# Running both retention head pairs, with the pooling mix between them, after the u projection

A Trainium2 kernel in raw Bass, reviewed for correctness before it was run.

## The reference

~~~python
import math
import jax, jax.numpy as jnp
from jax import lax
import numpy as np
D_MODEL = 1024
BATCH = 1
SEQ = 512
DEPTH = 2
RET_HEADS = 4
RET_QK_DIM = 128
RET_V_DIM = 256
RET_QK_W = RET_HEADS * RET_QK_DIM
RET_V_W = RET_HEADS * RET_V_DIM
RET_CHUNK = 128
ROPE_BASE = 10000.0
POOL_WINDOWS = (2, 4, 8, 16)
POOL_GROUPS = 4
POOL_GROUP_DIM = D_MODEL // 8
POOL_W = POOL_GROUPS * POOL_GROUP_DIM
N_BRANCH = 2
IN_W = 2 * RET_QK_W + 2 * RET_V_W + POOL_W + N_BRANCH * D_MODEL
IN_SPLITS = (RET_QK_W, 2 * RET_QK_W, 2 * RET_QK_W + RET_V_W, 2 * RET_QK_W + 2 * RET_V_W,
             2 * RET_QK_W + 2 * RET_V_W + POOL_W, 2 * RET_QK_W + 2 * RET_V_W + POOL_W + D_MODEL)
N_EXPERTS = 16
N_GROUPS = 4
EXPERTS_PER_GROUP = N_EXPERTS // N_GROUPS
TOP_K = 2
D_EXPERT = D_MODEL // 2
MOE_BLOCK = 256
EPS = 1e-6
kernel_name = "hybrid_retention_pool_grouped_moe_adaln"
def rmsnorm(x, g):
    xf = x.astype(jnp.float32)
    y = xf * lax.rsqrt(jnp.mean(xf * xf, axis=-1, keepdims=True) + EPS)
    return y.astype(x.dtype) * g
def modulate(h, shift, scale):
    return h * (1.0 + scale[:, None, :]) + shift[:, None, :]
def rotary(t, pos):
    d = t.shape[-1]
    freqs = ROPE_BASE ** (-jnp.arange(0, d, 2, dtype=jnp.float32) / d)
    ang = pos[:, None] * freqs[None, :]
    cos = jnp.cos(ang).astype(t.dtype)
    sin = jnp.sin(ang).astype(t.dtype)
    t1, t2 = t[..., : d // 2], t[..., d // 2:]
    return jnp.concatenate([t1 * cos - t2 * sin, t1 * sin + t2 * cos], axis=-1)
def retention_chunkwise(q, k, v):
    b, h, s, dk = q.shape
    dv = v.shape[-1]
    c = RET_CHUNK
    n = s // c
    dt = q.dtype
    log_gamma = jnp.log(1.0 - 2.0 ** (-5.0 - jnp.arange(h, dtype=jnp.float32)))
    idx = jnp.arange(c, dtype=jnp.float32)
    rel = idx[:, None] - idx[None, :]
    causal = rel >= 0
    decay_in = jnp.where(causal[None], jnp.exp(log_gamma[:, None, None] * jnp.where(causal, rel, 0.0)[None]), 0.0)
    xi = jnp.exp(log_gamma[:, None] * (idx[None, :] + 1.0))
    zeta = jnp.exp(log_gamma[:, None] * (c - 1.0 - idx[None, :]))
    gamma_c = jnp.exp(log_gamma * c).astype(dt)
    qc = q.reshape(b, h, n, c, dk)
    kc = k.reshape(b, h, n, c, dk)
    vc = v.reshape(b, h, n, c, dv)
    scores = jnp.einsum('bhncd,bhnmd->bhncm', qc, kc) * decay_in[None, :, None].astype(dt)
    y_inner = jnp.einsum('bhncm,bhnme->bhnce', scores, vc)
    kv = jnp.einsum('bhnmd,bhnme->nbhde', kc * zeta[None, :, None, :, None].astype(dt), vc)
    def step(state, kv_n):
        return state * gamma_c[None, :, None, None] + kv_n, state
    _, prev = lax.scan(step, jnp.zeros((b, h, dk, dv), dt), kv)
    y_cross = jnp.einsum('bhncd,nbhde->bhnce', qc * xi[None, :, None, :, None].astype(dt), prev)
    return (y_inner + y_cross).reshape(b, h, s, dv)
def head_norm(y):
    yf = y.astype(jnp.float32)
    return (yf * lax.rsqrt(jnp.mean(yf * yf, axis=-1, keepdims=True) + EPS)).astype(y.dtype)
def multiscale_pool(u, pool_w, pool_scale):
    b, s, _ = u.shape
    ug = u.reshape(b, s, POOL_GROUPS, POOL_GROUP_DIM)
    cs = jnp.cumsum(ug.astype(jnp.float32), axis=1)
    cs = jnp.pad(cs, ((0, 0), (1, 0), (0, 0), (0, 0)))
    t = jnp.arange(s)
    win = jnp.array(POOL_WINDOWS, dtype=jnp.int32)
    lo = jnp.maximum(t[:, None] + 1 - win[None, :], 0)
    gidx = jnp.arange(POOL_GROUPS)[None, :]
    window_sum = cs[:, 1:] - cs[:, lo, gidx]
    count = jnp.minimum(t[:, None] + 1, win[None, :]).astype(jnp.float32)
    mix = (window_sum / count[None, :, :, None] - ug.astype(jnp.float32)).astype(u.dtype)
    y = jnp.einsum('bsgc,gcd->bsgd', mix, pool_w).reshape(b, s, POOL_W)
    return y * pool_scale
def mixer(h, w_in, w_ret_o, pool_w, pool_scale, w_pool_o, w_out):
    b, s, _ = h.shape
    proj = h @ w_in
    q, k, v, g, u, a_ret, a_pool = jnp.split(proj, IN_SPLITS, axis=-1)
    def heads(t, d):
        return t.reshape(b, s, RET_HEADS, d).transpose(0, 2, 1, 3)
    pos = jnp.arange(s, dtype=jnp.float32)
    qh = rotary(heads(q, RET_QK_DIM), pos)
    kh = rotary(heads(k, RET_QK_DIM), pos) * (RET_QK_DIM ** -0.5)
    y = retention_chunkwise(qh, kh, heads(v, RET_V_DIM))
    y = head_norm(y).transpose(0, 2, 1, 3).reshape(b, s, RET_V_W)
    y_ret = (jax.nn.silu(g) * y) @ w_ret_o
    y_pool = multiscale_pool(u, pool_w, pool_scale) @ w_pool_o
    merged = jax.nn.sigmoid(a_ret) * y_ret + jax.nn.sigmoid(a_pool) * y_pool
    return merged @ w_out
def route(hf, w_router, b_router):
    t = hf.shape[0]
    logits = (hf @ w_router).astype(jnp.float32) + b_router.astype(jnp.float32)
    probs = jax.nn.softmax(logits, axis=-1)
    grouped = probs.reshape(t, N_GROUPS, EXPERTS_PER_GROUP)
    group_score = lax.top_k(grouped, TOP_K)[0].sum(-1)
    sel_group = jnp.argmax(group_score, axis=-1)
    in_group = jnp.take_along_axis(grouped, sel_group[:, None, None], axis=1)[:, 0]
    top_p, top_local = lax.top_k(in_group, TOP_K)
    expert_idx = sel_group[:, None] * EXPERTS_PER_GROUP + top_local
    weights = top_p / jnp.sum(top_p, axis=-1, keepdims=True)
    return expert_idx, weights
def moe(h, w_router, b_router, w_gate, w_up, w_down):
    b, s, d = h.shape
    t = b * s
    hf = h.reshape(t, d)
    expert_idx, weights = route(hf, w_router, b_router)
    a = t * TOP_K
    e_flat = expert_idx.reshape(a)
    tok_flat = jnp.arange(a, dtype=jnp.int32) // TOP_K
    w_flat = weights.reshape(a)
    order = jnp.argsort(e_flat)
    e_sorted = e_flat[order]
    counts = jnp.bincount(e_flat, length=N_EXPERTS)
    padded = ((counts + MOE_BLOCK - 1) // MOE_BLOCK) * MOE_BLOCK
    start = jnp.cumsum(counts) - counts
    pad_end = jnp.cumsum(padded)
    pad_start = pad_end - padded
    dest = pad_start[e_sorted] + (jnp.arange(a) - start[e_sorted])
    n_slots = a + N_EXPERTS * MOE_BLOCK
    n_blocks = n_slots // MOE_BLOCK
    slot_tok = jnp.zeros((n_slots,), jnp.int32).at[dest].set(tok_flat[order])
    slot_w = jnp.zeros((n_slots,), jnp.float32).at[dest].set(w_flat[order])
    block_e = jnp.minimum(jnp.searchsorted(pad_end, jnp.arange(n_blocks) * MOE_BLOCK, side='right'), N_EXPERTS - 1)
    xb = hf[slot_tok].reshape(n_blocks, MOE_BLOCK, d)
    def expert_block(args):
        xblk, e = args
        return (jax.nn.silu(xblk @ w_gate[e]) * (xblk @ w_up[e])) @ w_down[e]
    yb = lax.map(expert_block, (xb, block_e))
    y_slots = yb.reshape(n_slots, d) * slot_w[:, None].astype(yb.dtype)
    return jax.ops.segment_sum(y_slots, slot_tok, num_segments=t).reshape(b, s, d)
def setup_inputs(seed: int = 0) -> dict:
    key = jax.random.key(seed)
    ks = jax.random.split(key, 20)
    f32 = jnp.float32
    nrm = lambda k, shape, sc: jax.random.normal(k, shape, f32) * sc
    return {
        "x": nrm(ks[0], (BATCH, SEQ, D_MODEL), 1.0),
        "c": nrm(ks[1], (BATCH, D_MODEL), 1.0),
        "w_ada": nrm(ks[2], (DEPTH, D_MODEL, 6 * D_MODEL), 0.5 * D_MODEL ** -0.5),
        "b_ada": nrm(ks[3], (DEPTH, 6 * D_MODEL), 0.02),
        "norm1_g": 1.0 + nrm(ks[4], (DEPTH, D_MODEL), 0.02),
        "norm2_g": 1.0 + nrm(ks[5], (DEPTH, D_MODEL), 0.02),
        "w_in": nrm(ks[6], (DEPTH, D_MODEL, IN_W), D_MODEL ** -0.5),
        "w_ret_o": nrm(ks[7], (DEPTH, RET_V_W, D_MODEL), RET_V_W ** -0.5),
        "pool_w": nrm(ks[8], (DEPTH, POOL_GROUPS, POOL_GROUP_DIM, POOL_GROUP_DIM), POOL_GROUP_DIM ** -0.5),
        "pool_scale": 1.0 + nrm(ks[9], (DEPTH, POOL_W), 0.1),
        "w_pool_o": nrm(ks[10], (DEPTH, POOL_W, D_MODEL), POOL_W ** -0.5),
        "w_out": nrm(ks[11], (DEPTH, D_MODEL, D_MODEL), D_MODEL ** -0.5),
        "w_router": nrm(ks[12], (D_MODEL, N_EXPERTS), D_MODEL ** -0.5),
        "b_router": nrm(ks[13], (N_EXPERTS,), 0.01),
        "w_e_gate": nrm(ks[14], (DEPTH, N_EXPERTS, D_MODEL, D_EXPERT), D_MODEL ** -0.5),
        "w_e_up": nrm(ks[15], (DEPTH, N_EXPERTS, D_MODEL, D_EXPERT), D_MODEL ** -0.5),
        "w_e_down": nrm(ks[16], (DEPTH, N_EXPERTS, D_EXPERT, D_MODEL), D_EXPERT ** -0.5),
        "final_g": 1.0 + nrm(ks[17], (D_MODEL,), 0.02),
    }
def reference(x, c, w_ada, b_ada, norm1_g, norm2_g, w_in, w_ret_o, pool_w, pool_scale, w_pool_o, w_out,
              w_router, b_router, w_e_gate, w_e_up, w_e_down, final_g):
    cond = jax.nn.silu(c)
    for l in range(DEPTH):
        mod = cond @ w_ada[l] + b_ada[l]
        sh1, sc1, g1, sh2, sc2, g2 = jnp.split(mod, 6, axis=-1)
        h = modulate(rmsnorm(x, norm1_g[l]), sh1, sc1)
        x = x + g1[:, None, :] * mixer(h, w_in[l], w_ret_o[l], pool_w[l], pool_scale[l], w_pool_o[l], w_out[l])
        h = modulate(rmsnorm(x, norm2_g[l]), sh2, sc2)
        x = x + g2[:, None, :] * moe(h, w_router, b_router, w_e_gate[l], w_e_up[l], w_e_down[l])
    return rmsnorm(x, final_g)
_drawn_inputs = setup_inputs
def setup_inputs(seed=0):
    import zlib
    import numpy as np
    out = dict(_drawn_inputs(seed))
    spreads = {}
    factors = {}
    for name, (base, spread) in spreads.items():
        noise = np.random.default_rng([zlib.crc32(name.encode()), seed]).standard_normal(out[name].shape)
        drawn = base * np.exp(spread * noise) if base else spread * noise
        out[name] = __import__('jax').numpy.asarray(drawn.astype(out[name].dtype))
    for name, factor in factors.items():
        out[name] = (out[name] * factor).astype(out[name].dtype)
    return out
~~~

## The kernel before

This version passed the check below.

Parts that the change does not touch are left out, as marked.

~~~python
from contextlib import ExitStack
import numpy as np
import concourse.bass as bass
from concourse import mybir
F32 = mybir.dt.float32
F32R = mybir.dt.float32r
I32 = mybir.dt.int32
ALU = mybir.AluOpType
ACT = mybir.ActivationFunctionType
AX = mybir.AxisListType.X
P = 128
D = 1024
T = 512
DEPTH = 2
NT = T // P
HEADS = 4
DK = 128
DV = 256
WINDOWS = (2, 4, 8, 16)
NE = 16
NG = 4
EPS = 1e-6
CAP = 128
LEVELS = T // CAP
NOV = 2 * T // CAP - 1
NSLOT = (NE + NOV) * CAP
GROUPS = [("q", 4), ("k", 4), ("v0", 4), ("v1", 4), ("u", 4), ("g0", 4), ("g1", 4), ("ap0", 4), ("P0", 2),
          ("ap1", 4), ("P1", 2), ("ar0", 4), ("R0", 4), ("ar1", 4), ("R1", 4), ("O0", 4), ("O1", 4)]
NAMES = [g for g, _ in GROUPS]
W_IN_COLUMN = {"q": 0, "k": 1, "v0": 2, "v1": 3, "g0": 4, "g1": 5, "u": 6, "ar0": 7, "ar1": 8, "ap0": 9, "ap1": 10}
FIRST = {g: sum(n for _, n in GROUPS[:i]) for i, (g, _) in enumerate(GROUPS)}
LAST = {g: FIRST[g] + n - 1 for g, n in GROUPS}
NGROUP = len(GROUPS)
MIX = sum(n for _, n in GROUPS)
EXP = 12
PROD = MIX + EXP * NE
NADA = 12
ADA_PIECES = 4
RAW_SLOTS = 8
W_SLOTS = 4
PRE = 4 * ADA_PIECES
RAW_MIX = MIX + NADA * ADA_PIECES
RAW = RAW_MIX + EXP * NE
PIECES = PRE + DEPTH * RAW
AHEAD = 8
LANDS = 16 * (RAW - AHEAD) // RAW_SLOTS
def layer_stream():
    out = [("w", q) for q in range(W_SLOTS)]
    for q in range(MIX):
        ends = [i for i, g in enumerate(NAMES) if LAST[g] == q]
        if ends and ends[0] < NADA:
            out += [("ada", ends[0], j) for j in range(ADA_PIECES)]
# ... lines 53 to 55 left out
STREAM = layer_stream()
RAW_OF_W = {s[1]: r for r, s in enumerate(STREAM) if s[0] == "w"}
RAW_OF_ADA = {s[1:]: r for r, s in enumerate(STREAM) if s[0] == "ada"}
UNIT_LIST = [("h1", 8), ("q", 4), ("k", 4), ("mix", 4), ("y", 8), ("pw", 4), ("m0", 4), ("m1", 4), ("h2", 8)]
UNITS = dict(UNIT_LIST)
UNIT0 = {name: sum(n for _, n in UNIT_LIST[:i]) for i, (name, _) in enumerate(UNIT_LIST)}
NUNIT = sum(UNITS.values())
SPLIT_LIST = [u for u in UNIT_LIST if u[0] not in ("q", "k", "mix")]
SPLIT0 = {name: sum(n for _, n in SPLIT_LIST[:i]) for i, (name, _) in enumerate(SPLIT_LIST)}
NSPLIT = sum(n for _, n in SPLIT_LIST)
CONST_WIDTH = [("ident", P), ("causal", P), ("before", P), ("ones", P), ("iota", P), ("diag", 4 * P),
               ("diag0", 64), ("off", 64), ("xi", 4), ("vscale", 4), ("tokid", 4), ("rev16", 16), ("rev4", 4),
               ("ecap", 16), ("blockid", NOV), ("eid", 16), ("eps", 1), ("wr", 8 * NE), ("br", NE)]
CONST_AT = {}
NCONST = 0
# ... lines 71 to 73 left out
GAMMA = [1.0 - 2.0 ** (-5.0 - h) for h in range(HEADS)]
GAMMA_C = [g ** P for g in GAMMA]
def constants():
# ... lines 77 to 85 left out
    put("iota", np.tile(i, (P, 1)))
# ... lines 87 to 101 left out
    put("rev16", np.tile(16 - np.arange(16), (P, 1)))
    put("rev4", np.tile(4 - np.arange(4), (P, 1)))
    put("ecap", np.tile(CAP * np.arange(16), (P, 1)))
    put("blockid", np.tile(np.arange(NOV), (P, 1)))
    put("eid", np.tile(np.arange(16), (P, 1)))
# ... lines 107 to 114 left out
def build(nc, w, x_in, c_in, consts, rotary, ada_rows, pool_w, pool_scale, final_g, out):
    mod = nc.dram_tensor("mod_rows", (4 + DEPTH * NADA, 512), F32, kind="Internal").ap()
    x_state = nc.dram_tensor("x_state", (P, NT * D), F32, kind="Internal").ap()
    h_rows = nc.dram_tensor("h_rows", (T, D), F32, kind="Internal").ap()
    y_rows = nc.dram_tensor("y_rows", (NSLOT, D), F32, kind="Internal").ap()
    with ExitStack() as ctx:
        def sem(name):
            return ctx.enter_context(nc.semaphore(name))
        at = (nc.sbuf_base + 63) // 64 * 64
        def region(kib):
            nonlocal at
            at += int(kib * 1024)
            return at - int(kib * 1024)
        def sb(name, shape, dtype, offset):
            return nc.alloc_sbuf_tensor_at(name, shape, dtype, offset=offset)
# ... lines 130 to 135 left out
        A = region(32)
# ... lines 137 to 157 left out
        B = region(16)
# ... lines 159 to 164 left out
        C = region(16)
# ... lines 166 to 241 left out
        ps = ctx.enter_context(nc.psum_tensor("ps", [P, 8, 512], F32))
# ... lines 243 to 248 left out
        acc_ready = sem("acc_ready")
        acc_free = sem("acc_free")
        unit_ready = sem("unit_ready")
        unit_hi = sem("unit_hi")
# ... lines 253 to 263 left out
        kv_ready = sem("kv_ready")
        kv_used = sem("kv_used")
        state_ready = sem("state_ready")
        y_ready = sem("y_ready")
        y_read = sem("y_read")
        y_std_ready = sem("y_std_ready")
        gate_sig = sem("gate_sig")
# ... lines 271 to 321 left out
        def w_done(l, q):
            return l * PROD + (q + 1 + W_SLOTS)
        def acc_value(l, g, t):
            return l * (4 * NGROUP) + (4 * g + t + 1 + 4)
        def unit_value(l, name, n):
            return l * NUNIT + (UNIT0[name] + n + 1)
        OV_STEPS = 22
        FILLS = 16 * -(-NOV * CAP // T)
# ... lines 330 to 358 left out
        def expert_piece(first, n, r):
            return ahead[:, n - RAW_SLOTS] if first and n >= RAW_SLOTS else raw[:, r % RAW_SLOTS]
        @block.scalar
        def _(act):
# ... lines 363 to 378 left out
            def unit_hi_half(l, name, n, dst, scale=1.0):
                act.wait_ge(unit_ready, unit_value(l, name, n))
                bank = 4 + (UNIT0[name] + n) % 2
                act.activation(dst, ps[:, bank].rearrange("p (a b) -> p a b", a=4) if len(dst.shape) == 3 else ps[:, bank],
                               ACT.Copy, scale=scale).then_inc(unit_hi, 1)
            def transposed_hi(l, name, dst, tiles, quads):
# ... lines 385 to 392 left out
            def retention_head(l, h):
                for n in range(3):
                    i = 3 * h + n
                    act.wait_ge(kv_used, l * 12 + (i + 1 + 2))
                    act.activation(state[:, n], kv_sum[:, n], ACT.Copy, scale=GAMMA_C[h]).then_inc(state_ready, 1)
                for n in range(NT):
                    act.wait_ge(y_read, l * 16 + (4 * h + n + 1 + 2))
                    act.activation(y_sq[:], y[:, n, h * DV:(h + 1) * DV], ACT.Square,
                                   accum_out=y_ss[:, 4 * h + n:4 * h + n + 1])
                    act.drain()
            def retention_pair(l, h0):
                retention_head(l, h0)
                retention_head(l, h0 + 1)
            def head_deviations(l, pair):
                act.activation(y_std[:, 8 * pair:8 * pair + 8], y_ss[:, 8 * pair:8 * pair + 8], ACT.Sqrt,
                               bias=k("eps"), scale=1.0 / DV).then_inc(y_std_ready, 1)
            def acc_wait(l, g, t):
                if t < 3:
                    act.wait_ge(acc_ready, l * (3 * NGROUP) + (3 * g + t + 1))
                else:
                    act.wait_ge(w_used, w_done(l, LAST[NAMES[g]]))
            def read_group(l, g):
                name = NAMES[g]
                for t in range(NT):
                    if name in ("v0", "v1"):
                        half = int(name[1])
                        acc_wait(l, g, t)
                        for j in range(2):
                            h = 2 * half + j
                            last = act.activation(y[:, t, h * DV:(h + 1) * DV], ps[:, t, j * DV:(j + 1) * DV],
                                                  ACT.Copy, scale=k("vscale")[:, h:h + 1])
                        last.then_inc(acc_free, 1)
                    elif name == "u":
                        if t == 0:
                            act.wait_ge(x_saved, l * 16 + 16)
                        acc_wait(l, g, t)
                        act.activation(u[:, t], ps[:, t], ACT.Copy).then_inc(acc_free, 1)
                    elif name in ("g0", "g1"):
                        acc_wait(l, g, t)
                        act.wait_ge(gated, l * 8 + (4 * int(name[1]) + t + 1))
                        act.activation(tmp[:, t % 2], ps[:, t], ACT.Sigmoid).then_inc(gate_sig, 1)
                    elif name in ("ap0", "ap1"):
                        acc_wait(l, g, t)
                        act.activation(merged[:, int(name[2]), t], ps[:, t], ACT.Sigmoid).then_inc(acc_free, 1)
                    elif name in ("ar0", "ar1"):
                        acc_wait(l, g, t)
                        if name == "ar1":
                            act.wait_ge(merged_add, l * 8 + (t + 1))
                        act.activation(sig_ret[:, t], ps[:, t], ACT.Sigmoid).then_inc(acc_free, 1)
            def misc(l, name):
                if name == "u":
                    retention_pair(l, 0)
                    head_deviations(l, 0)
                elif name == "g0":
                    retention_pair(l, 2)
                    head_deviations(l, 1)
                elif name == "ap0":
                    transposed_hi(l, "y", yT_hi, range(NT), range(2))
                    for g in range(4):
                        unit_hi_half(l, "pw", g, ypT_hi[:, g], scale=pscale[:, g:g + 1])
                elif name == "ar1":
                    transposed_hi(l, "m0", hT_hi, range(NT), [0])
                elif name == "R1":
                    transposed_hi(l, "m1", hT_hi, range(NT), [1])
            def expert(l, e, odd, first=False, last=False):
                E = l * NE + e
                q0 = l * PROD + e * EXP
                def hi_e(n):
                    r = 12 * odd + n
                    if first and n >= RAW_SLOTS:
                        act.wait_ge(ahead_landed[(n - RAW_SLOTS) // 4], l * 16 + 16)
                    else:
                        base = l * LANDS + (e - odd) * (16 * EXP // RAW_SLOTS)
                        turn = (PRE + RAW_MIX + r) // RAW_SLOTS + (1 if first else 0)
                        act.wait_ge(landed[r % RAW_SLOTS], base + 16 * turn)
                    act.wait_ge(w_used, q0 + (MIX + n + 1))
                    act.activation(w_hi[:, n % W_SLOTS], expert_piece(first, n, r), ACT.Copy).then_inc(w_hi_ready, 1)
                def sig(half):
                    act.wait_ge(w_used, q0 + (MIX + 4 * half + 4 + W_SLOTS))
                    act.activation(tmp[:, half, 0:256], ps[:, half, 0:256], ACT.Sigmoid).then_inc(act_sig, 1)
                def hidT(half):
                    act.wait_ge(hidT_ready, E * 2 + (half + 1))
                    act.activation(hidT_hi[:, 256 * half:256 * half + 256], ps[:, 6 + half, 0:256],
                                   ACT.Copy).then_inc(hidT_hi_ready, 1)
                hi_e(4)
                hi_e(5)
                sig(0)
                hi_e(6)
                hi_e(7)
                hidT(0)
                hi_e(8)
                hi_e(9)
                sig(1)
                hi_e(10)
# ... lines 487 to 501 left out
            with act.Fori(0, DEPTH) as l:
# ... lines 503 to 507 left out
                for q in range(MIX):
                    for g in range(NGROUP):
                        if LAST[NAMES[g]] == q:
                            read_group(l, g)
                            misc(l, NAMES[g])
                    if q + W_SLOTS < MIX:
                        hi(l, q + W_SLOTS, RAW_OF_W[q + W_SLOTS])
# ... lines 515 to 555 left out
        def _(v):
            v.sem_inc(raw_used, RAW_SLOTS)
            v.sem_inc(y_copied, 1)
            v.sem_inc(acc_free, 4)
            v.sem_inc(unit_free, 2)
            v.sem_inc(kv_used, 2)
            v.sem_inc(y_read, 2)
            v.sem_inc(gated, 2)
            v.wait_ge(wr_hi_ready, 1)
# ... lines 565 to 574 left out
            def ada_products(wait_piece, slot0, acc):
                for j in range(ADA_PIECES):
                    wait_piece(j)
                    for i in range(2):
                        piece = raw[:, (slot0 + j) % RAW_SLOTS, 512 * i:512 * i + 512]
                        c = cond[:, 2 * j + i:2 * j + i + 1]
                        if j == 0 and i == 0:
                            one = v.tensor_scalar(ada_acc[:, acc], piece, c, None, ALU.mult)
                        else:
                            one = v.scalar_tensor_tensor(ada_acc[:, acc], piece, c, ada_acc[:, acc], ALU.mult, ALU.add)
                        if i == 1:
# ... lines 586 to 632 left out
            def acc_wait(l, g, t):
                if t < 3:
                    v.wait_ge(acc_ready, l * (3 * NGROUP) + (3 * g + t + 1))
                else:
                    v.wait_ge(w_used, w_done(l, LAST[NAMES[g]]))
            def read_group(l, g):
                name = NAMES[g]
                for t in range(NT):
                    if name in ("q", "k"):
                        dst = (q_rot if name == "q" else k_rot)[:, t]
                        if name == "q" and t == 0:
                            v.wait_ge(rope_landed, l * 16 + 16)
# ... lines 645 to 651 left out
                        v.tensor_tensor(b4[:, :, 64:128], a4[:, :, 0:64], sin[:, :, 64:128].broadcast_to([P, HEADS, 64]),
                                        ALU.mult).then_inc(acc_free, 1)
                        v.drain()
                        v.tensor_tensor(dst, dst, tmp[:, t % 2], ALU.add).then_inc(rot_done, 1)
                    elif name in ("g0", "g1"):
                        pair = int(name[1])
                        acc_wait(l, g, t)
                        v.wait_ge(gate_sig, l * 8 + (4 * pair + t + 1))
                        v.tensor_tensor(tmp[:, t % 2], tmp[:, t % 2], ps[:, t], ALU.mult).then_inc(acc_free, 1)
                        v.drain()
                        for j in range(2):
# ... lines 663 to 666 left out
                        one.then_inc(gated, 1)
                    elif name in ("P0", "P1"):
                        acc_wait(l, g, t)
                        v.wait_ge(acc_free, acc_value(l, g - 1, t))
                        m = merged[:, int(name[1]), t]
                        v.tensor_tensor(m, m, ps[:, t], ALU.mult).then_inc(acc_free, 1)
                    elif name in ("R0", "R1"):
                        acc_wait(l, g, t)
                        v.wait_ge(acc_free, acc_value(l, g - 1, t))
                        m = merged[:, int(name[1]), t]
                        v.tensor_tensor(sig_ret[:, t], sig_ret[:, t], ps[:, t], ALU.mult).then_inc(acc_free, 1)
                        v.drain()
                        v.tensor_tensor(m, m, sig_ret[:, t], ALU.add).then_inc(merged_add, 1)
            def read_output(l, half, t):
# ... lines 681 to 684 left out
                cols = slice(512 * half, 512 * half + 512)
                v.tensor_tensor(tmp[:, t % 2], ps[:, t], gate_row[:, cols], ALU.mult).then_inc(acc_free, 1)
                v.drain()
                v.tensor_tensor(x[:, t, cols], x[:, t, cols], tmp[:, t % 2], ALU.add).then_inc(x_added, 1)
            def retention_pair(l, h0):
                def mask(h):
                    v.wait_ge(score_ready, l * HEADS + (h + 1))
# ... lines 692 to 694 left out
                def kv(h):
                    for n in range(3):
                        i = 3 * h + n
                        if n != 1:
                            v.wait_ge(kv_ready, l * 8 + (2 * h + n // 2 + 1))
                        v.wait_ge(state_ready, l * 12 + (i + 1))
                        if n == 0:
                            v.tensor_copy(kv_sum[:, 0], ps[:, 6, 0:DV]).then_inc(kv_used, 1)
                        else:
                            src = ps[:, 6, DV:2 * DV] if n == 1 else ps[:, 0, 0:DV]
                            v.scalar_tensor_tensor(kv_sum[:, n], kv_sum[:, n - 1], GAMMA_C[h], src, ALU.mult,
                                                   ALU.add).then_inc(kv_used, 1)
                        v.drain()
                def y_tiles(h, part, bank):
                    v.wait_ge(y_ready, l * 8 + (2 * h + part + 1))
                    for n in (2 * part, 2 * part + 1):
                        v.tensor_scalar(y[:, n, h * DV:(h + 1) * DV], ps[:, bank, DV * (n % 2):DV * (n % 2) + DV],
                                        k("xi")[:, h:h + 1], None, ALU.mult).then_inc(y_read, 1)
                mask(h0)
                kv(h0)
                mask(h0 + 1)
                y_tiles(h0, 0, 1)
                y_tiles(h0, 1, 2)
                kv(h0 + 1)
                y_tiles(h0 + 1, 0, 3)
                y_tiles(h0 + 1, 1, 1)
            def head_scales(l, pair):
                v.wait_ge(y_std_ready, l * 2 + (pair + 1))
                v.reciprocal(y_rs[:, 8 * pair:8 * pair + 8], y_std[:, 8 * pair:8 * pair + 8])
                v.drain()
            def misc(l, name):
                if name == "v0":
                    for which, dst in (("q", qT), ("k", kT)):
                        for t in range(NT):
                            v.wait_ge(unit_ready, unit_value(l, which, t))
                            v.tensor_copy(dst[:, :, t * P:(t + 1) * P],
                                          ps[:, 4 + (UNIT0[which] + t) % 2].rearrange("p (a b) -> p a b", a=HEADS)
                                          ).then_inc(unit_free, 1)
                elif name == "u":
                    retention_pair(l, 0)
                    head_scales(l, 0)
                elif name == "g0":
                    for g in range(4):
                        v.wait_ge(unit_ready, unit_value(l, "mix", g))
                        v.tensor_copy(mixT[:, g], ps[:, 4 + (UNIT0["mix"] + g) % 2]).then_inc(unit_free, 1)
                    retention_pair(l, 2)
                    head_scales(l, 1)
                elif name == "ap0":
                    for t in range(NT):
                        for j in range(2):
                            unit_lo_half(l, "y", 2 * t + j, yT_hi, yT_lo, t, j)
                    for g in range(4):
                        v.wait_ge(unit_hi, l * NSPLIT + (SPLIT0["pw"] + g + 1))
                        v.scalar_tensor_tensor(ypT_lo[:, g], ps[:, 4 + (UNIT0["pw"] + g) % 2], pscale[:, g:g + 1],
                                               ypT_hi[:, g], ALU.mult, ALU.subtract).then_inc(unit_free, 1)
                elif name == "ar1":
                    for t in range(NT):
                        unit_lo_half(l, "m0", t, hT_hi, hT_lo, t, 0)
                elif name == "R1":
                    for t in range(NT):
                        unit_lo_half(l, "m1", t, hT_hi, hT_lo, t, 1)
            def ada_step(l, g):
                if 1 <= g <= NADA:
                    a = g - 1
                    v.wait_ge(mod_stored[(a + 1) % 2], l * (8 * NADA) + 16 * ((3 + a) // 2 + 1))
                    ada_finish(l * NADA + (4 + a), a in (4, 5, 10, 11))
                if g < NADA:
                    r0 = RAW_OF_ADA[(g, 0)]
                    ada_products(lambda j: v.wait_ge(landed[(r0 + j) % RAW_SLOTS], land_value(l, r0 + j)), r0, g % 2)
            def route_tokens(l):
                lg3 = lg[:].rearrange("p (t e) -> p t e", e=NE)
                pr3 = probs[:].rearrange("p (t e) -> p t e", e=NE)
                pr4 = probs[:].rearrange("p (s e) -> p s e", e=4)
                rt3 = rt[:].rearrange("p (t e) -> p t e", e=NE)
                rt4 = rt[:].rearrange("p (s e) -> p s e", e=4)
                s43 = s4[:].rearrange("p (t g) -> p t g", g=NG)
                s4b3 = s4b[:].rearrange("p (t g) -> p t g", g=NG)
                pairs3 = pairs[:].rearrange("p (a b) -> p a b", b=6)
                pos3 = pos[:].rearrange("p (t e) -> p t e", e=NE)
                ch3 = chosen[:].rearrange("p (t e) -> p t e", e=NE)
                hots = [hot1[:].rearrange("p (t e) -> p t e", e=NE), hot2[:].rearrange("p (t e) -> p t e", e=NE)]
                def wide(a, n=NE):
                    return a.unsqueeze(2).broadcast_to([P, NT, n])
                def tt(dst, a, b, op):
                    one = v.tensor_tensor(dst, a, b, op)
                    v.drain()
# ... lines 781 to 897 left out
            def expert(l, e, odd, first=False, last=False):
                E = l * NE + e
# ... lines 900 to 944 left out
            with v.Fori(0, DEPTH) as l:
# ... lines 946 to 950 left out
                for q in range(LAST["O0"] + 1):
                    for g in range(NGROUP - 1):
                        if LAST[NAMES[g]] == q:
                            read_group(l, g)
                            if NAMES[g] == "O0":
                                for t in range(NT):
                                    read_output(l, 0, t)
                            misc(l, NAMES[g])
                            ada_step(l, g)
                    lo(l, q + W_SLOTS, RAW_OF_W[q + W_SLOTS])
# ... lines 961 to 1021 left out
                    v.scalar_tensor_tensor(x[:, t], y_pair[:, t, 0], wts[:, t:t + 1], x[:, t], ALU.mult, ALU.add)
                    v.drain()
                    v.scalar_tensor_tensor(x[:, t], y_pair[:, t, 1], wts[:, 4 + t:5 + t], x[:, t], ALU.mult,
                                           ALU.add).then_inc(x_final, 1)
            v.wait_ge(norm_rows, DEPTH * 64 + 48)
            for t in range(NT):
                inverse_deviation(DEPTH * 8, t)
                v.scalar_tensor_tensor(x[:, t], x[:, t], x_rs[:, t:t + 1], scale_row[:], ALU.mult,
                                       ALU.mult).then_inc(norm_done, 1)
        @block.tensor
        def _(pe):
            pe.sem_inc(w_used, W_SLOTS)
            pe.sem_inc(xgT_ready, 2)
            pe.wait_ge(consts_landed, 16)
            def three_passes(dst, a_hi, a_lo, b_hi, b_lo, start, stop):
                pe.matmul(dst, a_lo, b_hi, start=start, stop=False)
                pe.matmul(dst, a_hi, b_lo, start=False, stop=False)
                return pe.matmul(dst, a_hi, b_hi, start=False, stop=stop)
            def product(l, g, j, t):
                name, n = GROUPS[g]
                left_hi, left_lo = {"P": (ypT_hi, ypT_lo), "R": (yT_hi, yT_lo)}.get(name[0], (hT_hi, hT_lo))
                q = FIRST[name] + j
                s = q % W_SLOTS
                if t == 0:
                    pe.wait_ge(raw_used, raw_value(l, RAW_OF_W[q]))
                if j == 0:
                    pe.wait_ge(acc_free, l * (4 * NGROUP) + (4 * g + t + 1))
                for i in range(2):
                    cols = slice(t * P, (t + 1) * P)
                    w_cols = slice(512 * i, 512 * i + 512)
                    mm = three_passes(ps[:, t], left_hi[:, 2 * j + i, cols], left_lo[:, 2 * j + i, cols],
                                      w_hi[:, s, w_cols], w_lo[:, s, w_cols],
                                      j == 0 and i == 0, j == n - 1 and i == 1)
                if j == n - 1 and t < NT - 1:
                    mm.then_inc(acc_ready, 1)
                if t == NT - 1:
                    mm.then_inc(w_used, 1)
            def group(l, g):
                name, n = GROUPS[g]
                if name in ("g0", "g1"):
                    h0 = 2 * int(name[1])
                    pe.wait_ge(kv_used, l * 12 + (3 * h0 + 6 + 2))
                    pe.wait_ge(y_read, l * 16 + (4 * h0 + 8 + 2))
                for j in range(n):
                    for t in range(NT):
                        product(l, g, j, t)
            def group_tile(l, g, t):
                for j in range(GROUPS[g][1]):
                    product(l, g, j, t)
            def unit(l, name, n):
                pe.wait_ge(unit_free, l * NUNIT + (UNIT0[name] + n + 1))
                return ps[:, 4 + (UNIT0[name] + n) % 2]
            def units_done(l, name):
                n = UNITS[name]
                pe.wait_ge(unit_free, l * NUNIT + (UNIT0[name] + n + 2))
            def transposes(l, name, n, src):
                bank = unit(l, name, n)
                for i in range(4):
                    one = pe.transpose(bank[:, i * P:(i + 1) * P], src[:, i * P:(i + 1) * P], ident)
                one.then_inc(unit_ready, 1)
            def norm_transposes(l, which, name, t):
                pe.wait_ge(h_ready, l * 8 + (4 * which + t + 1))
                for j in range(2):
                    transposes(l, name, 2 * t + j, h_nat[:, t % 2, 512 * j:512 * j + 512])
            def retention_pair(l, h0):
                def score(h):
                    for n in range(NT):
                        cols = slice(n * P, (n + 1) * P)
                        one = pe.matmul(ps[:, 4 + h % 2, cols], kT[:, h, cols], qT[:, h, cols], start=True, stop=True)
                    one.then_inc(score_ready, 1)
                def kv(h):
                    pe.wait_ge(kv_used, l * 12 + (3 * h + 2))
                    for n in range(2):
                        one = pe.matmul(ps[:, 6, DV * n:DV * n + DV], k_rot[:, n, h * DK:(h + 1) * DK],
                                        y[:, n, h * DV:(h + 1) * DV], start=True, stop=True)
                    one.then_inc(kv_ready, 1)
                    pe.matmul(ps[:, 0, 0:DV], k_rot[:, 2, h * DK:(h + 1) * DK], y[:, 2, h * DV:(h + 1) * DV],
                              start=True, stop=True).then_inc(kv_ready, 1)
                def y_tiles(h, part, bank):
                    if part == 0:
                        pe.wait_ge(score_masked, l * HEADS + (h + 1))
                    for n in (2 * part, 2 * part + 1):
                        dst = ps[:, bank, DV * (n % 2):DV * (n % 2) + DV]
                        one = pe.matmul(dst, scores[:, h % 2, n * P:(n + 1) * P], y[:, n, h * DV:(h + 1) * DV],
                                        start=True, stop=n == 0)
                        if n:
                            pe.wait_ge(state_ready, l * 12 + (3 * h + n + 3))
                            one = pe.matmul(dst, qT[:, h, n * P:(n + 1) * P], state[:, n - 1], start=False, stop=True)
                    one.then_inc(y_ready, 1)
                score(h0)
                score(h0 + 1)
                pe.wait_ge(acc_free, acc_value(l, NAMES.index("u" if h0 == 0 else "g0"), NT - 1))
                kv(h0)
                y_tiles(h0, 0, 1)
                y_tiles(h0, 1, 2)
                kv(h0 + 1)
                y_tiles(h0 + 1, 0, 3)
                pe.wait_ge(y_read, l * 16 + (4 * h0 + 2 + 2))
                y_tiles(h0 + 1, 1, 1)
            def ada_reduce(a_all, slot):
                pe.wait_ge(ada_mac, a_all + 1)
                if not isinstance(a_all, int) or a_all:
                    pe.wait_ge(ada_row_ready, a_all)
                pe.matmul(ps[0:1, 7], k("ones")[:, 0:1], ada_acc[:, slot], start=True, stop=True).then_inc(ada_sum, 1)
            def misc(l, name):
                if name == "v0":
                    pe.wait_ge(rot_done, l * 8 + 8)
                    for which, src in (("q", q_rot), ("k", k_rot)):
                        for t in range(NT):
                            transposes(l, which, t, src[:, t])
                    units_done(l, "k")
                elif name == "u":
                    retention_pair(l, 0)
                elif name == "g0":
                    pe.wait_ge(score_masked, l * HEADS + 2)
                    for g in range(4):
                        bank = unit(l, "mix", g)
                        for t in range(NT):
                            src = u[:, t, g * P:(g + 1) * P]
                            if t == 0:
                                pe.matmul(bank[:, 0:16], src, k("diag0")[:, 16 * g:16 * g + 16], start=True, stop=True)
                                one = pe.matmul(bank[:, 16:P], src, k("diag")[:, g * P + 16:(g + 1) * P], start=True, stop=True)
                            else:
                                pe.matmul(bank[:, t * P:(t + 1) * P], src, k("diag")[:, g * P:(g + 1) * P],
                                          start=True, stop=False)
                                one = pe.matmul(bank[:, t * P:t * P + 16], u[:, t - 1, g * P:(g + 1) * P],
                                                k("off")[:, 16 * g:16 * g + 16], start=False, stop=True)
                        one.then_inc(unit_ready, 1)
                    units_done(l, "mix")
                    retention_pair(l, 2)
                elif name == "ap0":
                    pe.wait_ge(gated, l * 8 + (8 + 2))
                    for t in range(NT):
                        for j in range(2):
                            transposes(l, "y", 2 * t + j, y[:, t, 512 * j:512 * j + 512])
                    pe.wait_ge(pw_landed, l * 32 + 32)
                    for g in range(4):
                        bank = unit(l, "pw", g)
                        pe.matmul(bank, pw[:, g], mixT[:, g], start=True, stop=True).then_inc(unit_ready, 1)
                    units_done(l, "pw")
                elif name == "ar1":
                    pe.wait_ge(merged_add, l * 8 + 4)
                    for t in range(NT):
                        transposes(l, "m0", t, merged[:, 0, t])
                elif name == "R1":
                    pe.wait_ge(merged_add, l * 8 + 8)
                    for t in range(NT):
                        transposes(l, "m1", t, merged[:, 1, t])
                    units_done(l, "m1")
            def gathered_transposes(E, slot):
                pe.wait_ge(gathered[slot], (E - slot) * 8 + 16)
                for j in range(2):
                    for i in range(4):
# ... lines 1175 to 1177 left out
            def expert(l, e, odd, first=False, last=False):
                E = l * NE + e
# ... lines 1180 to 1228 left out
            with pe.Fori(0, DEPTH) as l:
# ... lines 1230 to 1236 left out
                for g in range(1, NGROUP - 1):
                    group(l, g)
                    misc(l, NAMES[g])
                    if 1 <= g <= NADA:
                        ada_reduce(l * NADA + (4 + g - 1), (g - 1) % 2)
# ... lines 1242 to 1273 left out
                one.then_inc(idx_sum, 1)
                pe.wait_ge(acc_free, acc_value(l, NGROUP - 1, NT - 1))
                gathered_transposes(l * NE, 0)
                expert(l, 0, 0, first=True)
# ... lines 1278 to 1286 left out
                with pe.If(count > 0):
                    pe.wait_ge(y_copied, l * NE + (NE + 1))
                    apart(pe)
                    with pe.Fori(0, count) as slot:
# ... lines 1291 to 1301 left out
                        for n in range(EXP):
# ... lines 1303 to 1309 left out
                            for i in range(2):
                                piece = o_w[:, 512 * i:512 * i + 512]
                                if n < 8:
                                    mm = pe.matmul(ps[:, n // 4], o_xT[:, 2 * (n % 4) + i], piece,
                                                   start=n % 4 == 0 and i == 0, stop=n % 4 == 3 and i == 1)
                                else:
                                    mm = pe.matmul(ps[:, 2 + i], o_hidT[:, n - 8], piece, start=n == 8, stop=n == 11)
                            mm.then_inc(ov_step, 1)
                pe.nop()
        @block.gpsimd
        def _(pool):
# ... lines 1321 to 1339 left out
            def expert(l, e, odd, first=False, last=False):
                E = l * NE + e
# ... lines 1342 to 1357 left out
            with pool.Fori(0, DEPTH) as l:
# ... lines 1359 to 1423 left out
                with pool.If(count > 0):
                    apart(pool)
                    with pool.Fori(0, count) as slot:
# ... lines 1427 to 1432 left out
                        for n in range(EXP):
                            pool.wait_ge(ov_step, b * OV_STEPS + (5 + n if n < 8 else 17 + n - 8))
                            apart(pool)
                            pool.dma_start(o_w[:], w[bass.ds(l * RAW + e * EXP + (PRE + RAW_MIX + n), 1)].rearrange("o p n -> (o p) n")
# ... lines 1437 to 1457 left out
def weight_stream(w_ada, w_in, w_ret_o, w_pool_o, w_out, w_gate, w_up, w_down):
# ... lines 1459 to 1467 left out
    for l in range(DEPTH):
        for s in STREAM:
            if s[0] == "ada":
                a, j = s[1:]
                layer, c = (l, 4 + a) if a < 8 else (min(l + 1, DEPTH - 1), a - 8)
                out[n] = rows(w_ada[layer], j, c)
            else:
                g = group_of[s[1]]
                j = s[1] - FIRST[g]
                m, c = {"P": (w_pool_o, int(g[-1] == "1")), "R": (w_ret_o, int(g[-1] == "1")),
                        "O": (w_out, int(g[-1] == "1"))}.get(g[0], (w_in, W_IN_COLUMN.get(g)))
                out[n] = rows(m[l], j, c)
            n += 1
# ... lines 1481 to 1492 left out
def kernel(x, c, w_ada, b_ada, norm1_g, norm2_g, w_in, w_ret_o, pool_w, pool_scale, w_pool_o, w_out,
# ... lines 1494 to 1527 left out
    args = [nc.dram_tensor(name, a.shape, mybir.dt.from_np(a.dtype), kind="ExternalInput").ap()
            for name, a in arrays.items()]
    out = nc.dram_tensor("out", (T, D), F32, kind="ExternalOutput").ap()
# ... lines 1531 to 1534 left out
~~~

## The change

The version moves the second pair of retention heads and the pooling mix from after the g0 projection to right after the u projection. Both pairs then run before g0, with at most the pooling mix between them, and g0 and g1 follow with no retention work between them. The Tensor, Vector and Scalar programs get the same new order. The waits guarding the accumulator banks are retargeted: g0 now waits for all four heads, and the second pair waits for the first pair's output tiles to be read.

~~~diff
--- before.py
+++ after.py
@@ -441,11 +441,10 @@
                         act.activation(sig_ret[:, t], ps[:, t], ACT.Sigmoid).then_inc(acc_free, 1)
             def misc(l, name):
                 if name == "u":
                     retention_pair(l, 0)
+                    retention_pair(l, 2)
                     head_deviations(l, 0)
-                elif name == "g0":
-                    retention_pair(l, 2)
                     head_deviations(l, 1)
                 elif name == "ap0":
                     transposed_hi(l, "y", yT_hi, range(NT), range(2))
                     for g in range(4):
@@ -731,14 +730,13 @@
                                           ps[:, 4 + (UNIT0[which] + t) % 2].rearrange("p (a b) -> p a b", a=HEADS)
                                           ).then_inc(unit_free, 1)
                 elif name == "u":
                     retention_pair(l, 0)
-                    head_scales(l, 0)
-                elif name == "g0":
                     for g in range(4):
                         v.wait_ge(unit_ready, unit_value(l, "mix", g))
                         v.tensor_copy(mixT[:, g], ps[:, 4 + (UNIT0["mix"] + g) % 2]).then_inc(unit_free, 1)
                     retention_pair(l, 2)
+                    head_scales(l, 0)
                     head_scales(l, 1)
                 elif name == "ap0":
                     for t in range(NT):
                         for j in range(2):
@@ -1057,12 +1055,11 @@
                 if t == NT - 1:
                     mm.then_inc(w_used, 1)
             def group(l, g):
                 name, n = GROUPS[g]
-                if name in ("g0", "g1"):
-                    h0 = 2 * int(name[1])
-                    pe.wait_ge(kv_used, l * 12 + (3 * h0 + 6 + 2))
-                    pe.wait_ge(y_read, l * 16 + (4 * h0 + 8 + 2))
+                if name == "g0":
+                    pe.wait_ge(kv_used, l * 12 + (12 + 2))
+                    pe.wait_ge(y_read, l * 16 + (16 + 2))
                 for j in range(n):
                     for t in range(NT):
                         product(l, g, j, t)
             def group_tile(l, g, t):
@@ -1109,9 +1106,11 @@
                             one = pe.matmul(dst, qT[:, h, n * P:(n + 1) * P], state[:, n - 1], start=False, stop=True)
                     one.then_inc(y_ready, 1)
                 score(h0)
                 score(h0 + 1)
-                pe.wait_ge(acc_free, acc_value(l, NAMES.index("u" if h0 == 0 else "g0"), NT - 1))
+                pe.wait_ge(acc_free, acc_value(l, NAMES.index("u"), NT - 1))
+                if h0:
+                    pe.wait_ge(y_read, l * 16 + (8 + 2))
                 kv(h0)
                 y_tiles(h0, 0, 1)
                 y_tiles(h0, 1, 2)
                 kv(h0 + 1)
@@ -1131,9 +1130,8 @@
                             transposes(l, which, t, src[:, t])
                     units_done(l, "k")
                 elif name == "u":
                     retention_pair(l, 0)
-                elif name == "g0":
                     pe.wait_ge(score_masked, l * HEADS + 2)
                     for g in range(4):
                         bank = unit(l, "mix", g)
                         for t in range(NT):
~~~

## The check

The check is the build for the chip, then a run in the instruction-level simulator with its race detector on. The run must end, and the outputs must be finite and agree with the reference within bounds. The ways it can end:

A. it passes
B. a data race: two accesses to the same memory (SBUF, PSUM or DRAM) that nothing orders, a PSUM bank conflict among them
C. a semaphore race: a wait that different increments can meet, or an increment or clear that is not ordered with a wait and can change what the wait sees
D. deadlock or hang: instructions wait on each other for ever, whether the build finds the cycle, the simulator stops, or the run times out
E. NaN or inf turns up in an output or on the way
F. wrong values: finite, but they differ from the reference by more than the check allows
G. a read of memory that was never written or still holds another tile's data, or an access out of bounds
H. the build refuses the kernel: no space, an operand or instruction that the hardware rules do not allow, or a check of the builder such as low-precision accumulation
I. the chip stops the program with an error

## The review, before the run

**PSUM banks 0 to 3.** These serve as projection accumulators, as the third kv product (bank 0) and as retention outputs (banks 1, 2, 3, then 1 again).
- The old second pair waited for g0's accumulators to be read. The new one still waits for u's (`acc_value(l, NAMES.index("u"), NT - 1)` = 68l+24), already met by then.
- Banks 1 to 3 therefore depend on `pe.wait_ge(y_read, l * 16 + (8 + 2))`. Vector seeds `y_read` with 2, and heads 0 and 1 add 4 each. Value 10 means every pair-0 tile has been read.
- Bank 0 and bank 6 depend on `kv_used >= 12l + 3h + 2` inside `kv(h)`. For h=2 that is 8, the seed 2 plus six uses by heads 0 and 1.
- The reuse of bank 1 inside pair 2 waits for `4*h0+4` = 12, so its first two tiles have been read.

**Handing the banks to g0.** `kv_used >= 12l+14` and `y_read >= 16l+18` are the seed plus all 12 and all 16 increments of the layer. They cover bank 0 and banks 1 to 3. g1 needs no retention wait, because no retention work lies between g0 and g1. Its per-tile `acc_free` wait at `j == 0` covers g0's accumulators.

**Banks 4 and 5.**
- Pair-0 scores are protected by `score_masked >= 4l+2` before mix.
- Mix uses units 16 to 19 on banks 4, 5, 4, 5. `units_done(l, "mix")` asks for 22 = 2+20, so all four copies are finished before `score(2)` and `score(3)`.
- The later y transposes reuse these banks after g0's `y_read` wait, which follows both pair-2 masks in Vector order.

**Program order across engines.**
- Tensor runs pair 0, mix, pair 2, then `ada_reduce`.
- Vector runs pair 0, mix copies, pair 2, both `head_scales`, then `ada_step`.
- Scalar runs pair 0, pair 2, then both deviations. Vector only asks for `y_std_ready` after pair 2, so the delayed Sqrt closes no cycle.
- Tensor mix units 2 and 3 wait for Vector's first copies. Vector reaches those after pair 0, which needs nothing from mix.

**Weight and ada stream.** At q=19 all engines do this work before converting weight 23. Weights 20 to 22 were converted at q=16 to 18, and retention needs no new weight. The ada pieces are still consumed before weight 23, matching `layer_stream`. `ada_reduce` after u uses products made at g=3, so no wait points forward.

**state, kv_sum, scores.**
- Scalar's state copy for head 2 waits for head 2's `kv_used`. Its kv matmuls come after head 1's reads in Tensor order.
- `mask(2)` overwrites `scores[:, 0]` after Vector has waited for all pair-0 `y_ready`.
- Vector's `state_ready` wait still protects `kv_sum` from being overwritten early.

**y, y_ss, y_std, y_rs.** Pair 2 writes only the columns of heads 2 and 3. Each Square is followed by `act.drain()`, so `head_deviations(l, 0)` sees complete sums. g0's in-place gating follows `head_scales`, whose wait places it after Scalar's Squares. Its drain covers the same-engine dependence on the y tiles.

**u and mixT.** Mix reads u after pair 0's `acc_free` wait, which covers all four Scalar copies. `mixT` is written before pair 2 in both versions, so any overlap with pair-2 data would already have broken the earlier version. If it overlies x, the chain x_saved, u copy, mix matmul, `unit_ready` orders it. It now runs beside Scalar's Squares of head 1. A shared `y_sq` is ruled out because pair 2 already wrote `y_sq` while `mixT` was live.

**Shapes and numerics.** Operands, arithmetic and increments per layer are unchanged. Only order and waits move, for both trips of `l`.

**Least trusted place.** The replacement wait before `kv(h0)` with h0=2 deserves the least trust, since the `acc_free` wait beside it no longer protects anything. The `y_read` and `kv_used` counts above close it. The omitted allocation lines leave a small risk of an unseen overlap.

Chances: A 93%, B 3%, C 1%, D 1%, E 0.3%, F 1%, G 0.4%, H 0.2%, I 0.1%.

Forecast: A

## The result

The version passed the check.

## Which parts matter

Each of these was run through the same check:

- the change without its part at lines 445 to 447 (from `head_deviations(l, 0)`) of the kernel before: deadlocked ("DeadlockException: Deadlock detected! / simulate(): machine quiescent with 18 timeline(s) still parked — deadlock: /   core 0 I-2546: parked on SemWait { wait: SyncWait { sync_type: semaphore, id: 131, ant_name: Some("y_ready"), wait_mode: sem_ge_reg, wait_value: None, wait_reg: Some("DVE_tmp_2522") }, receive_overhead_ns: 7 }")
- the change without its part at lines 1061 to 1064 (from `if name in ("g0", "g1"):`) of the kernel before: failed with a data race ("PsumBankConflict: PSUM bank conflict (core 0): DVE READ(ps) and the earlier PE WRITE(ps) both use PSUM bank 1, partitions 0-31, and nothing orders them: the earlier instruction is PE instruction #652 and engine DVE is only synchronized with PE instructions through #639. Two engines may not access one 2048-byte PSUM bank within the same 32-partition quadrant at the same time, reads included and whether or not their bytes overlap (here partitions 0-127 on PE and 0-127 on DVE): the bank is one single-ported RAM per partition and the hardware does not arbitr")
- the change without its part at lines 1113 to 1113 (from `pe.wait_ge(acc_free, acc_value(l, NAMES.index("u" if h0 == 0 else "g0"`) of the kernel before: deadlocked ("DeadlockException: Deadlock detected! / simulate(): machine quiescent with 6 timeline(s) still parked — deadlock: /   core 0 I-2525: parked on SemWait { wait: SyncWait { sync_type: semaphore, id: 128, ant_name: Some("kv_ready"), wait_mode: sem_ge_reg, wait_value: None, wait_reg: Some("DVE_tmp_2522") }, receive_overhead_ns: 11 }")

## Why

The move holds because all three programs changed order together and the bank waits were renumbered for the new order. Three runs with one part left out decide most of this.

**Scalar's order.**
- In Tensor's code, pair 2 now precedes group g0. In `y_tiles`, head 2's tile 1 waits `pe.wait_ge(state_ready, l * 12 + (3 * h + n + 3))`, which is 12l+10. Allowing for a seed of 3, which the waits on `state_ready` imply but the lines shown do not print, that count needs Scalar's first state copy for head 2.
- With the Scalar part left out, the copy comes after `read_group` for g0. That read needs g0's products, which Tensor issues after pair 2.
- Tensor then waits for Scalar, Scalar's copy lies behind Tensor's g0, and Vector waits for Tensor. The run ended in a deadlock with Vector parked on `y_ready`. By count that is head 2's first tiles, 8l+5. The parked places of Scalar and Tensor are not printed.

**Banks handed to g0.**
- g0 writes banks 0 to 3. Its `acc_free` wait at `j == 0` is satisfied by u's reads and says nothing about retention.
- Vector's last retention reads are head 3's tiles 2 and 3, in bank 1. The new `pe.wait_ge(y_read, l * 16 + (16 + 2))` covers them: the seed of 2 plus all 16 increments. The `kv_used` wait of 12l+14 is the seed of 2 plus all 12.
- With the old wait, g0 asks only for 12l+8 and 16l+10, which is pair 0. The run failed with a PSUM conflict in bank 1 between a Vector read and a Tensor write. Head 3's read against g0's tile 1 is the pairing that fits. Head 2's read of that bank is closed by the wait of 16l+12 inside pair 2.

**The wait before pair 2's kv.**
- The old line names g0 for `h0 == 2`: 68l+28, the seed of 4 plus six groups of four reads. In Tensor's code that wait would now precede g0's matmuls, and only reads of those matmuls can raise the count to 28.
- Tensor would wait for its own later work. The run deadlocked, with Vector parked on `kv_ready`, which matches `kv(2)` asking for 8l+5.
- Naming u makes it 68l+24, already met.

**The added `y_read` wait of 16l+10.** The third run removed it together with the `acc_free` change, so it was never tested alone. `units_done(l, "mix")` already asks for 48l+22, the seed of 2 plus 20 unit reads. Vector makes the four mix copies after its pair-0 reads, so the added wait may be redundant. Whether the detector accepts that chain alone: not run.

**Vector's `head_scales(l, 0)`.** It now follows pair 2. Left after pair 0, it would make Vector wait for `y_std_ready` before pair 2. Scalar signals that only after its own pair 2, which needs Vector's `kv_used`. That reading gives a deadlock; not run.

**Mix and scores in banks 4 and 5.** Mix follows `score_masked` at 4l+2. Pair 2's scores follow the 48l+22 wait, so every mix copy is finished.

**Not settled.** Several allocation lines and some bodies are left out. The passing run supports them, but the text does not show them. Nothing shown measures a gain in speed.

## On a chip

The PSUM page of the Trainium skill says that two engines on one bank and quadrant at the same time raise an error and can get wrong data, so the bank waits carry the same weight on a chip; no chip run is shown. Timing on a chip, and whether the new order of the retention pairs saves any, rest on nothing shown.

## The review in hindsight

The forecast was right. The step that decided it was counting the g0 waits: "the seed plus all 12 and all 16 increments of the layer". The run with the old waits failed in bank 1, one of the banks that count covers. The engine-by-engine order also matches the deadlock seen when Scalar alone kept its old order. The other deadlock came from Tensor keeping its old `acc_free` wait, not an old order.

One step seems overstated: "Banks 1 to 3 therefore depend on `pe.wait_ge(y_read, l * 16 + (8 + 2))`". The review quoted `units_done(l, "mix")` only for banks 4 and 5. Yet that wait already puts pair 2 behind Vector's mix copies, which follow every pair-0 read in Vector's code.

So the place named as least trusted probably has a second guard. Bank 1 at the g0 hand-over had no such second guard, as the conflict without the new waits shows. This did not alter the outcome.

## What to carry to other kernels

When a block of work moves across another in a multi-engine kernel, move it in every engine's program: one engine left in the old order deadlocked here. Then recompute each wait that names a neighbour. A wait kept for a result of work that now comes later on the same engine deadlocks, and a wait that still names only the earlier block can let a PSUM bank be overwritten while it is read.
